# A change to a kernel

A Trainium2 kernel in raw Bass. Each change is traced through the code before it is run; then its result is given, and at the end why.

## The inputs

From the reference program:

~~~python
D_MODEL = 1024
BATCH = 1
SEQ = 128
DEPTH = 1
DEC_BATCH = 1
DEC_SEQ = 512
PAST_LEN = 128
GRID_W = 64
POOL_WIDTH = 512
POOL_GROUPS = 4
POOL_GROUP_DIM = POOL_WIDTH // POOL_GROUPS
POOL_WINDOWS = (2, 4, 8, 16)
N_RET_HEADS = 4
RET_DK = 128
RET_DV = 256
RET_QK_WIDTH = N_RET_HEADS * RET_DK
RET_V_WIDTH = N_RET_HEADS * RET_DV
IN_WIDTH = POOL_WIDTH + 2 * RET_QK_WIDTH + 2 * RET_V_WIDTH
RET_CHUNK = 128
N_BRANCHES = 2
N_EXPERTS = 16
EXPERT_FF = 2816
EC_CAPACITY_FACTOR = 2
ROPE_BASE = 10000.0
EPS = 1e-6
kernel_name = "hybrid_pool_retention_ec_moe_diffusion_step"
_drawn_inputs = setup_inputs
def setup_inputs(seed: int = 0) -> dict:
    key = jax.random.key(seed)
    ks = jax.random.split(key, 26)
    f32 = jnp.float32
    nrm = lambda k, shape, s: jax.random.normal(k, shape, f32) * s
    gamma0 = 1.0 - 2.0 ** (-5.0 - np.arange(N_RET_HEADS, dtype=np.float32))
    decay_init = jnp.asarray(np.log(-np.log(gamma0)).astype(np.float32))
    return {
        "x_prompt": nrm(ks[0], (BATCH, SEQ, D_MODEL), 1.0),
        "x_sample": nrm(ks[1], (DEC_BATCH, DEC_SEQ, D_MODEL), 1.0),
        "c": nrm(ks[2], (DEC_BATCH, D_MODEL), 1.0),
        "state_ret": nrm(ks[3], (DEC_BATCH, DEPTH, 2, N_RET_HEADS, RET_DK, RET_DV), 1.0),
        "c_ctx": nrm(ks[4], (D_MODEL,), 1.0),
        "w_ada": nrm(ks[5], (DEPTH, D_MODEL, 6 * D_MODEL), 0.5 * D_MODEL ** -0.5),
        "b_ada": nrm(ks[6], (DEPTH, 6 * D_MODEL), 0.02),
        "norm1_g": 1.0 + nrm(ks[7], (DEPTH, D_MODEL), 0.02),
        "w_in": nrm(ks[8], (DEPTH, D_MODEL, IN_WIDTH), D_MODEL ** -0.5),
        "w_pool": nrm(ks[9], (DEPTH, POOL_GROUPS, POOL_GROUP_DIM, POOL_GROUP_DIM), POOL_GROUP_DIM ** -0.5),
        "pool_scale": 1.0 + nrm(ks[10], (DEPTH, POOL_WIDTH), 0.02),
        "w_pool_out": nrm(ks[11], (DEPTH, POOL_WIDTH, D_MODEL), POOL_WIDTH ** -0.5),
        "ret_decay": decay_init[None, None, :] + nrm(ks[12], (DEPTH, 2, N_RET_HEADS), 0.05),
        "ret_gn_g": 1.0 + nrm(ks[13], (DEPTH, RET_V_WIDTH), 0.02),
        "w_ret_out": nrm(ks[14], (DEPTH, RET_V_WIDTH, D_MODEL), RET_V_WIDTH ** -0.5),
        "w_branch_gate": nrm(ks[15], (DEPTH, D_MODEL, N_BRANCHES * D_MODEL), D_MODEL ** -0.5),
        "b_branch_gate": nrm(ks[16], (DEPTH, N_BRANCHES * D_MODEL), 0.02),
        "w_out": nrm(ks[17], (DEPTH, D_MODEL, D_MODEL), D_MODEL ** -0.5),
        "norm2_g": 1.0 + nrm(ks[18], (DEPTH, D_MODEL), 0.02),
        "w_router": nrm(ks[19], (DEPTH, D_MODEL, N_EXPERTS), D_MODEL ** -0.5),
        "w_exp_gate": nrm(ks[20], (DEPTH, N_EXPERTS, D_MODEL, EXPERT_FF), D_MODEL ** -0.5),
        "w_exp_up": nrm(ks[21], (DEPTH, N_EXPERTS, D_MODEL, EXPERT_FF), D_MODEL ** -0.5),
        "w_exp_down": nrm(ks[22], (DEPTH, N_EXPERTS, EXPERT_FF, D_MODEL), EXPERT_FF ** -0.5),
        "final_norm_g": 1.0 + nrm(ks[23], (D_MODEL,), 0.02),
    }
def setup_inputs(seed=0):
    import zlib
    import numpy as np
    out = dict(_drawn_inputs(seed))
    spreads = {}
    factors = {'pool_scale': 8.0,
     'ret_gn_g': 8.0,
     'b_branch_gate': 8.0,
     'norm2_g': 8.0,
     'final_norm_g': 2.907}
    for name, (base, spread) in spreads.items():
        noise = np.random.default_rng([zlib.crc32(name.encode()), seed]).standard_normal(out[name].shape)
        drawn = base * np.exp(spread * noise) if base else spread * noise
        out[name] = __import__('jax').numpy.asarray(drawn.astype(out[name].dtype))
    for name, factor in factors.items():
        out[name] = (out[name] * factor).astype(out[name].dtype)
    return out
~~~

## The kernel

This version passes the check below. Parts that the changes do not touch are left out, as marked.

~~~python
import numpy as np
import concourse.bass as bass
from concourse import mybir
from contextlib import ExitStack
F32 = mybir.dt.float32
F32R = mybir.dt.float32r
I32 = mybir.dt.int32
U32 = mybir.dt.uint32
ALU = mybir.AluOpType
ACT = mybir.ActivationFunctionType
AX = mybir.AxisListType
P = 128
D = 1024
KT = D // P
L_S, L_P = 512, 128
NS = L_S // P
NT = NS + 1
T = L_S + L_P
# ... lines 19 to 24 left out
NE = 16
FF = 2816
C_S, C_P = 2 * L_S // NE, 2 * L_P // NE
# ... lines 28 to 41 left out
FH = FF // 2
Q = P // 4
NX = 3
FC = FH // 4
# ... lines 46 to 52 stand in the diff
UP_BANK = (5, 6, 7)
FN = FC // 2
STEP = (("g", 0), ("d", 0), ("g", 1), ("d", 1), ("g", 2), ("d", 2), ("d", 3), ("g", 3), ("u", 0), ("u", 1), ("u", 2), ("u", 3))
POS = {piece: t for t, piece in enumerate(STEP)}
# ... lines 57 to 61 left out
AHEAD = 6
SPARE_END = L_P + Q - C_P
# ... lines 64 to 124 left out
    on = [[("on", h - 1, u)] if h else [] for u in range(3)]
# ... lines 126 to 132 left out
    for kind in ("q", "k"):
# ... lines 134 to 157 left out
    for kind in ("q", "k"):
# ... lines 159 to 164 left out
    for lt in ORDER:
# ... lines 166 to 173 left out
class Plan:
    def __init__(self, units, banks):
        self.at = {u: i for i, (u, _) in enumerate(units)}
        self.engine = [e for _, e in units]
        self.banks = banks
        self.n = len(units)
    def bank(self, u):
# ... lines 181 to 199 left out
def build(nc, x_prompt, x_sample, c, state_ret, c_ctx, w_ada, b_ada, norm1_g, w_in, w_pool, pool_scale,
# ... lines 201 to 203 left out
    with ctx:
        base = 16512
        def at(name, offset, shape, dt=F32):
            return nc.alloc_sbuf_tensor_at(name, shape, dt, offset=base + offset)
        A, X, CC, RT, HT, M0 = 0, 45056, 65536, 116736, 141312, 174080
# ... lines 209 to 258 left out
        small = misc("small", [P, 64])
        wr_sb = misc("wr_sb", [P, KT, NE])
        wp_sb = misc("wp_sb", [P, 4, P])
        dead = place[0]
# ... lines 263 to 284 left out
        ring = [at(f"ring{i}", o, [P, PIECE]) for i, o in enumerate(
# ... lines 286 to 302 left out
        top_v = at("top_v", dead + 30816, [NE, NX * Q])
        top_i = at("top_i", dead + 31200, [NE, CAP], U32)
        top_f = at("top_f", dead + 31584, [NE, NX * Q])
        x_g, xs_t = at("x_g", dead, [P, NX, DC]), at("xs_t", dead + 3072, [P, NX, KT * Q])
# ... lines 307 to 328 stand in the diff
        gate_p = at("gate_p", dead + 30496, [P, FTH, Q // 2])
        low, high, minus_high = kpow[:, 4:5], kpow[:, 5:6], kpow[:, 6:7]
        def unit(u):
            both = xu_a[:, :, 2 * u:2 * u + 2, :] if u < 8 else xu_b[:, :, 2 * u - 16:2 * u - 14, :]
# ... lines 333 to 335 left out
        bank = [ctx.enter_context(nc.psum_tensor(f"bank{i}", [P, 512], F32)) for i in range(8)]
        ada_ps = bank[7]
        h2_dram = nc.dram_tensor("h2_scratch", (T + Q - C_P, D), F32, kind="Internal").ap()
        acc_dram = nc.dram_tensor("acc_scratch", (T + Q - C_P, D), F32, kind="Internal").ap()
        h2_rows, acc_rows, ys_rows, yp_rows = (
            d.rearrange("t (c w) -> (t c) w", c=4) for d in (h2_dram, acc_dram, y_sample[0], y_prompt[0]))
        ada_dram = nc.dram_tensor("ada_scratch", (96, P), F32, kind="Internal").ap()
        def sem(name):
            return ctx.enter_context(nc.semaphore(name))
# ... lines 345 to 354 left out
        s_x2, s_fg = sem("s_x2done"), sem("s_fg")
        s_ms, s_sqrt, s_rstd, s_xn = sem("s_ms"), sem("s_sqrt"), sem("s_rstd"), sem("s_xn")
# ... lines 357 to 364 left out
        s_state, s_outst, s_stdma = sem("s_state"), sem("s_outst"), sem("s_stdma")
        s_mv, s_osq, s_on = sem("s_mv"), sem("s_osq"), sem("s_on")
# ... lines 367 to 373 stand in the diff
        s_mixfree = sem("s_mixfree")
        dve_step, act_step = sem("dve_step"), sem("act_step")
        s_sh2, s_lg = sem("s_sh2"), sem("s_lg")
        wo_full, wo_read = sem("wo_full"), sem("wo_read")
        s_h2, s_h2w, s_acc = sem("s_h2"), [sem(f"s_h2w{i}") for i in range(NT)], sem("s_acc")
        s_rmax, s_rexp, s_aff = sem("s_rmax"), sem("s_rexp"), sem("s_aff")
# ... lines 380 to 385 stand in the diff
        s_up2, s_upt, x_dve, x_act, s_xn2 = (sem(n) for n in ("s_up2", "s_upt", "x_dve", "x_act", "s_xn2"))
        s_hold = sem("s_hold")
        s_topp, s_xp, s_gath0 = sem("s_topp"), sem("s_xp"), sem("s_gath0")
# ... lines 389 to 394 stand in the diff
            r0 = SPARE_END + lt * P if lt < NS else 0
            return slice(r0, r0 + P)
# ... lines 397 to 414 left out
        def landed(n):
# ... lines 416 to 419 left out
        def load_vectors(eng, first, last):
            row = 0
            for i, v in enumerate((c[0], c_ctx, norm1_g[0], norm2_g[0], ret_gn_g[0], pool_scale[0],
                                   b_branch_gate[0], b_ada[0])):
                n = v.shape[0] // P
                if first <= i < last:
                    dst, landed = (cond_rows[row:row + n, :], s_cond) if i < 2 else (vec_rows[row - 16:row - 16 + n, :], s_vec)
# ... lines 427 to 430 left out
        def _(sp):
# ... lines 432 to 454 left out
            for n in range(11, len(BLOCKS)):
# ... lines 456 to 460 left out
                else:
                    sp.wait_ge(w_lo_done, NTH[left])
# ... lines 463 to 465 left out
            def gate_up(s, slot, up, i, e, half, ahead):
                sp.wait_ge(e_used, s + 1)
                src = (w_exp_gate, w_exp_up)[up][0, ahead:NE][expert_at(e)].rearrange("a (p k) f -> p (a k) f", k=KT)\
                    [:, 2 * i:2 * i + 2, (1 - half) * FH:(2 - half) * FH]
                sp.dma_start(ring[slot][:, 0:2 * FH].rearrange("p (k f) -> p k f", f=FH), src).then_inc(e_landed[slot], 16)
            def down(s, slot, i, e, half):
                sp.wait_ge(e_used, s + 1)
                src = w_exp_down[0, expert_at(e), (1 - half) * FH:(2 - half) * FH, :].rearrange("a (p f) d -> p (a f d)", f=FTH)\
                    [:, DOWN_AT[i] * D:(DOWN_AT[i] + DOWN_N[i]) * D]
                sp.dma_start(ring[slot][:, 0:DOWN_N[i] * D], src).then_inc(e_landed[slot], 16)
            def step(s, e, half, e_down):
                for t in range(RING):
                    slot = (FIRST + t) % RING
                    if half and t == EARLY - FIRST:
                        for lt in range(NT):
                            sp.wait_ge(s_h2w[lt], 16)
                    kind, i = STEP[t]
                    if kind == "d":
                        down(s + t, slot, i, e_down, 1 - half)
# ... lines 485 to 502 stand in the diff
        def _(pool):
# ... lines 504 to 517 left out
            ):
                pool.dma_start(dst, src).then_inc(s_const, 16)
# ... lines 520 to 618 left out
            for d in (h2_dram, acc_dram):
                pool.dma_start(d[L_P:SPARE_END, :], x_prompt[0, 0:Q - C_P, :]).then_inc(s_spare, 16)
# ... lines 621 to 627 left out
                pool.dma_start(x2[:, lt, :], x_dram(lt)).then_inc(s_x2in[lt], 16)
# ... lines 629 to 645 stand in the diff
            for cnd in range(2):
                for q in range(4):
                    pool.dma_start(g2_q[q * Q:(q + 1) * Q, cnd, :].rearrange("p (j q) -> p j q", j=2),
                                   ada_row(5, cnd)[:, 2 * q:2 * q + 2, :].to_broadcast([Q, 2, P])).then_inc(s_g2, 16)
# ... lines 650 to 661 stand in the diff
            hold()
            def expert(e):
# ... lines 664 to 668 left out
                pool.wait_ge(e_rows, NX * e + NX)
# ... lines 670 to 674 left out
            pool.wait_ge(e_comb, STEPS)
            pool.dma_start(fg_b[:], final_norm_g.rearrange("(a n) -> a n", a=1).to_broadcast([P, D])).then_inc(s_fg, 16)
            for q in range(4):
# ... lines 678 to 692 stand in the diff
            src = tr(("t", kind, lt))
            dst = (q_t if kind == "q" else k_t)[:, :, lt * P:(lt + 1) * P]
            nc.scalar.activation(dst, src[:, :].rearrange("p (a b) -> p a b", a=H), ACT.Copy).then_inc(tr_read["act"], 1)
        def on_t(h, u, tr):
            n = 2 if u < 2 else 1
            src = tr(("on", h, u))[:, 0:n * DV].rearrange("p (t a b) -> p a t b", t=n, a=2)
            dst = o_t[:, 2 * h:2 * h + 2, 2 * u * P:(2 * u + n) * P].rearrange("p a (t b) -> p a t b", t=n)
            nc.scalar.activation(dst, src, ACT.Copy).then_inc(tr_read["act"], 1)
        @block.scalar
        def _(act):
            steps = [0]
            def tick(ins):
                steps[0] += 1
                ins.then_inc(act_step, 1)
                act.wait_ge(act_step, steps[0])
            load_vectors(act, 0, 8)
            def split(nth):
# ... lines 710 to 712 left out
                act.wait_ge(*landed(INDEX[b]))
# ... lines 714 to 857 left out
            for b in MAIN:
# ... lines 859 to 866 left out
                for cc in range(4 if kind == "po" else 2):
                    for f in range(2):
# ... lines 869 to 890 left out
                        elif kind in ("sr", "sp"):
# ... lines 892 to 895 left out
                            dst, b0 = (mix, 8) if kind == "sr" else (sig_p, 0)
# ... lines 897 to 953 left out
            def evictions(r):
# ... lines 955 to 966 left out
                for c in range(4):
                    rows = slice(c * Q, c * Q + Q // 2)
                    nc.scalar.activation(silu_g[rows, 2, :], bank[1][rows, 0:FC], ACT.Copy).then_inc(e_evict, 1)
# ... lines 970 to 974 left out
            def up_copy(r):
                act.wait_ge(e_used, RING * r + RING + FIRST + RING)
                nc.scalar.activation(silu_g[:, 2, :], bank[UP_BANK[2]][:, 0:FC], ACT.Copy).then_inc(s_up2, 1)
            def even_step(e):
# ... lines 979 to 985 left out
                for j in range(2):
                    ins = nc.scalar.activation(xs_t[:, 2, :].rearrange("p (k t) -> p k t", t=Q)[:, :, j * Q // 2:(j + 1) * Q // 2],
                                               half, ACT.Copy)
                ins.then_inc(e_xt, 2)
            def odd_step(e):
# ... lines 991 to 1000 stand in the diff
                even_step(e)
                odd_step(e)
            evictions(STEPS - 2)
            silu(STEPS - 2)
# ... lines 1005 to 1024 stand in the diff
            def tick(ins):
                steps[0] += 1
                ins.then_inc(dve_step, 1)
                dve.wait_ge(dve_step, steps[0])
# ... lines 1029 to 1131 left out
            def rotate(s):
                kind, lt = "qk"[s // NT], s % NT
                dve.wait_ge(acc_read["act"], ACT_READ[kind, lt])
                if kind == "q":
                    if lt >= 2:
                        dve.wait_ge(tr_full, TR.full(("t", "q", lt - 2)))
                    dst = q_rope[:, lt % 2, :]
                else:
                    dst = k_n[:, lt, :]
# ... lines 1141 to 1198 left out
            def moments(h, u):
                tiles = range(2 * u, min(2 * u + 2, NT))
# ... lines 1201 to 1205 left out
                for lt in tiles:
                    done = s_mv
                    if u < 2:
                        steps[0] += 1
                        done = dve_step
# ... lines 1211 to 1325 left out
            def softmax(group, lo, n):
# ... lines 1327 to 1332 left out
                dve.wait_ge(s_rexp, group + 1)
                tick(nc.vector.reduce_sum(a, rows, AX.X))
                tick(nc.vector.reciprocal(b, a))
                nc.vector.tensor_tensor(rows, rows, b.unsqueeze(2).to_broadcast([P, n, NE]), ALU.mult).then_inc(s_aff, 1)
            def top_k(group, cap, c0):
                dve.wait_ge(tr_read["act"], TR_ACT["af", group, 0])
# ... lines 1339 to 1352 left out
            residual(2)
            second_norm(2)
# ... lines 1355 to 1360 stand in the diff
            own = ident[0:NE, NE - 1:NE]
            nc.vector.tensor_scalar(top_v[:, CAP:], top_v[:, C_S:CAP], own, None, ALU.mult)
            nc.vector.scalar_tensor_tensor(out=top_f[:, CAP:], in0=top_f[:, C_S:CAP], scalar=own,
                                           in1=edge[0:NE, 4, :], op0=ALU.mult, op1=ALU.add).then_inc(s_topp, 1)
# ... lines 1365 to 1370 stand in the diff
                nc.vector.tensor_copy(gate_all[:, :, x0:x1].rearrange("p e x -> p x e"), src).then_inc(gate_out, 1)
            def transpose_rows(x, dst=xs_t):
                return nc.vector.transpose(dst[:, x, :].rearrange("p (k t) -> p k t", k=KT),
                                           x_g[:, x, :].rearrange("p (r k) -> p k r", k=KT))
# ... lines 1375 to 1381 stand in the diff
            softmax(1, 0, NS)
            top_k(0, C_S, 0)
            dve.wait_ge(s_top, CAP // 8)
            nc.vector.tensor_copy(top_f[:, 0:C_S], top_i[:, 0:C_S]).then_inc(s_top, 1)
            lists(0, 0, 2, e_idx, s_idx)
# ... lines 1387 to 1393 stand in the diff
                ins.then_inc(s_xn2, 1)
# ... lines 1395 to 1404 left out
            def piece_sums(r, i, first, last):
                slot = (FIRST + POS["g", i]) % RING
                dve.wait_ge(e_landed[slot], 16 * r + (16 if slot >= FIRST else 32))
                w = ring[slot][:, 0:2 * FH].rearrange("p (k c n f) -> p k c n f", k=2, c=4, n=2)
                for j in range(first, last):
                    k, n, kk, nn, sign = SUMS[j]
                    nc.vector.tensor_tensor(sums[:, (N_SUM * i + j) % SUM_SLOTS], w[:, k, :, n, :], w[:, kk, :, nn, :],
                                            ALU.add if sign > 0 else ALU.subtract).then_inc(sums_done, 1)
            def gate_done(r, i):
                dve.wait_ge(e_used, RING * r + RING + FIRST + POS["g", i] + 1)
# ... lines 1415 to 1425 left out
            def combine(r):
# ... lines 1427 to 1453 left out
                nc.vector.tensor_tensor(gate_p[:], turned[:, :, 0:Q // 2], turned[:, :, Q // 2:], ALU.add).then_inc(e_comb, 1)
            def hidden(r, out):
                for x in range(2):
# ... lines 1457 to 1459 left out
                    nc.vector.tensor_tensor(hid[:, x, :], silu_g[:, x, :], bank[UP_BANK[x]][:, 0:FC], ALU.mult).then_inc(e_mul, 1)
                for x in range(2):
                    dve.wait_ge(e_mul, 2 * r + x + 4)
                    nc.vector.transpose(out[:, :, x * Q:(x + 1) * Q],
                                        hid[:, x, :].rearrange("p (r f) -> p f r", f=FTH)).then_inc(e_hid, 1)
# ... lines 1465 to 1469 left out
                nc.vector.tensor_tensor(out[:, :, 2 * Q:].rearrange("p f (j t) -> p f j t", j=2),
                                        turned.rearrange("p f (j t) -> p f j t", j=2),
# ... lines 1472 to 1478 stand in the diff
            tick(nc.vector.tensor_tensor(first, part[0], part[1], ALU.add))
            tick(nc.vector.tensor_tensor(first, first, part[2], ALU.add))
            tick(nc.vector.tensor_tensor(first, first, part[3], ALU.add))
# ... lines 1482 to 1486 left out
            dve.wait_ge(s_acc, 16 * NT)
# ... lines 1488 to 1490 left out
            def products(i):
                for x in range(NX):
                    dve.wait_ge(e_silu if x < 2 else e_comb, x % 2 + 1)
                    nc.vector.tensor_tensor(hid[:, x, :], silu_g[:, x, :], bank[UP_BANK[x]][:, 0:FC], ALU.mult).then_inc(e_mul, 1)
            def hidden_transpose(i, out):
                for x in range(NX):
                    dve.wait_ge(e_mul, NX * i + x + 1)
                    nc.vector.transpose(out[:, :, x * Q:(x + 1) * Q],
                                        hid[:, x, :].rearrange("p (r f) -> p f r", f=FTH)).then_inc(e_hid, 1)
            def scaled(dst, x):
                return nc.vector.scalar_tensor_tensor(
# ... lines 1502 to 1508 stand in the diff
                    scaled(out_rows[:, x, :], x).then_inc(e_out, 1)
            def rows_second(e):
                nc.vector.tensor_copy(idx_scatter[:].unsqueeze(1), idx_all[:, expert_at(e), :]).then_inc(e_idx, 1)
                for x in range(NX):
                    scaled(hid[:, x, 0:DC], x).then_inc(e_out, 1)
                for x in range(NX):
                    dve.wait_ge(e_out, 2 * NX * e + NX + x + 1)
                    nc.vector.tensor_tensor(out_rows[:, x, :], out_rows[:, x, :], hid[:, x, 0:DC], ALU.add).then_inc(e_rows, 1)
            def down_done(r):
                dve.wait_ge(e_used, RING * r + RING + FIRST + POS["d", 3] + 1)
            def even_step(e):
                nc.vector.tensor_copy(idx_gather[:].unsqueeze(1), idx_all[:, expert_at(e + 1), :]).then_inc(e_idx, 1)
# ... lines 1521 to 1529 left out
            def odd_step(e):
# ... lines 1531 to 1533 left out
                dve.wait_ge(e_rows, NX * e + NX)
                combine(2 * e + 1)
# ... lines 1536 to 1545 stand in the diff
            products(0)
            hidden_transpose(0, hid_t)
            with dve.Fori(0, NE - 1) as e:
                even_step(e)
                odd_step(e)
            done = 2 * NX * (NE - 1)
            step_sums(STEPS - 2)
            down_done(STEPS - 2)
# ... lines 1554 to 1581 stand in the diff
            def acc(u):
# ... lines 1583 to 1594 left out
            def ada(b):
                n = INDEX["ada", b]
                pe.wait_ge(*landed(n))
# ... lines 1598 to 1867 left out
            def router(i):
                lt = ORDER[i]
                pe.wait_ge(tr_read["act"], TR_READ_H2[lt])
                for k in range(KT):
                    ins = mm(bank[LG_BANK[lt]][:, lt * NE:(lt + 1) * NE], h2_t[:, i % 2, k * P:(k + 1) * P], wr_sb[:, k, :],
                             start=k == 0, stop=k == KT - 1)
                    if i == 3 and k == 0:
                        ins.then_inc(e_used, EARLY - 3)
                ins.then_inc(s_lg, 1)
            def aff_transpose(group, tiles):
                pe.wait_ge(s_aff, 2 - group)
                o = tr(("af", group, 0))
                for lt in tiles:
                    ins = transpose(o[0:NE, (lt % NS) * P:(lt % NS + 1) * P], aff[:, lt, :])
                    if lt == 0:
                        ins.then_inc(e_used, RING - EARLY)
                ins.then_inc(tr_full, 1)
            def spread(unit, top, tiles):
                o = tr(unit)
                for x in tiles:
                    for c in range(4):
# ... lines 1889 to 1901 stand in the diff
                pe.wait_ge(w_lo_done, NTH["wo", j])
                for i in range(2):
                    if j == 0:
                        wo_banks(i)
                    for kk in range(2):
                        if i == 0:
                            pe.wait_ge(s_glo, 24 + 2 * (2 * j + kk + 1))
                        for z in range(3):
                            for c in range(2):
# ... lines 1911 to 1913 left out
                                elif j == 3 and kk == 1 and z + i + c == 0:
                                    ins.then_inc(e_used, 1)
# ... lines 1916 to 1938 left out
            h2_transpose(4)
# ... lines 1940 to 1947 stand in the diff
                prompt_rows(t)
            def keep_warm(n):
                for i in range(n):
                    mm(bank[3][0:Q, 0:P], ident[:, 0:Q], ident[:, 0:P], start=True, stop=True)
# ... lines 1952 to 1958 stand in the diff
                w = ring[slot][:, 0:DOWN_N[i] * D].rearrange("p (f d) -> p f d", d=D)
                for j in range(DOWN_N[i]):
                    f = DOWN_AT[i] + j
                    for x in range(NX):
                        for c in range(4):
                            ins = mm(bank[5 + x // 2][c * Q:(c + 1) * Q, x % 2 * DC:(x % 2 + 1) * DC],
                                     hid_t[:, f, x * Q:(x + 1) * Q], w[:, j, c * DC:(c + 1) * DC],
                                     start=f == 0 and x != 1, stop=f == FTH - 1, skip_group_check=True)
                ins.then_inc(e_used, 1)
            def gate(r, i, slot):
# ... lines 1969 to 1980 left out
                ins.then_inc(e_used, 1)
            def up(i, slot):
                w = ring[slot][:, 0:2 * FH].rearrange("p (k f) -> p k f", f=FH)
                for x in range(NX) if i else reversed(range(NX)):
                    for kk in range(2):
                        k = 2 * i + kk
                        for c in range(4):
                            ins = mm(bank[UP_BANK[x]][c * Q:(c + 1) * Q, 0:FC], xs_t[:, x, k * Q:(k + 1) * Q],
                                     w[:, kk, c * FC:(c + 1) * FC], start=k == 0, stop=k == KT - 1)
                    if i == 3 and x < 2:
# ... lines 1991 to 1998 stand in the diff
                    kind, i = STEP[t]
# ... lines 2000 to 2006 left out
                    if (kind, i) == ("u", 0):
                        pe.wait_ge(e_xt, r + 2)
                        pe.wait_ge(e_out, NX * r + NX)
                    pe.wait_ge(e_landed[slot], 16 * r + (16 if slot >= FIRST else 32))
                    if kind == "g":
                        gate(r, i, slot)
                    elif kind == "d":
# ... lines 2014 to 2021 stand in the diff
                w = ring[slot][:, 0:DOWN_N[i] * D].rearrange("p (f d) -> p f d", d=D)
                for j in range(DOWN_N[i]):
                    f = DOWN_AT[i] + j
                    for c in range(4):
# ... lines 2026 to 2046 stand in the diff
           + [(k, 0, T, 2 * k + 2) for k in range(2, KT)])
# ... lines 2048 to 2088 left out
~~~

## The check

Each version is built for the chip and then run in the instruction-level simulator with its race detector on. The run must end, and the outputs must be finite and agree with the reference within bounds. A version can fail by a data race, a semaphore race, a deadlock, NaN or inf, wrong values, a read of memory that it has not written, or a refusal by the build. The simulator fills memory that was never written with NaN and refuses most reads of bytes that still belong to an earlier tile. The race detector takes semaphore waits and drains, with what follows from them, as order. Queue order serves between TensorE's matmuls and transposes, except in the row-tile case below; on another engine it does not order a compute instruction's write after an earlier compute instruction's read, whatever the distance. It also counts as data races, when nothing orders them, two engines on one PSUM bank and 32-partition quadrant, reads included; two matmuls from different row tiles of one tiling mode into one bank and quadrant; and two Pool instructions in which different Q7 cores both read or both write the same 16 partitions, the cores being counted from each operand's start partition. A wait on an engine's compute instruction covers its earlier compute instructions. Most reads of SBUF or PSUM bytes last written under another tensor's name are refused, padding included.

## Change 1, to the kernel above

~~~diff
--- before.py
+++ after.py
@@ -46,7 +46,11 @@
 DC = D // 4
 RING = 12
 STEPS = 2 * NE
-FIRST = 8
+FIRST = 6
+EARLY_PIECES = (("g", 0), ("g", 1), ("u", 0), ("u", 1), ("u", 2), ("u", 3), ("g", 2), ("g", 3))
+Y_ORDER = (4, 0, 1, 2, 3)
+ROW_ORDER = (2, 0, 1)
+NI = 6
 PIECE = 3 * D
 DOWN_AT, DOWN_N = (0, 3, 6, 9), (3, 3, 3, 2)
 EARLY = 9
@@ -307,22 +311,23 @@
         silu_g, hid = at("silu_g", dead + 6144, [P, NX, FC]), at("hid", dead + 10368, [P, NX, FC])
         hid_t, hid_last = at("hid_t", dead + 14592, [P, FTH, NX * Q]), at("hid_last", dead + 18816, [P, FTH, NX * Q])
         g2_q, out_rows = at("g2_q", dead + 23040, [P, 2, DC]), at("out_rows", dead + 25088, [P, NX, DC])
-        idx_all = at("idx_all", dead + 31968, [P, NE, NX], I32)
+        idx_all = at("idx_all", dead + 32544, [P, NE, NI], I32)
         gate_all = at("gate_all", dead + 32160, [P, NE, NX])
         gate_cur = at("gate_cur", dead + 32352, [P, NX])
-        idx_gather = at("idx_gather", dead + 32384, [P, NX], I32)
-        idx_scatter = at("idx_scatter", dead + 32416, [P, NX], I32)
+        idx_gather = at("idx_gather", dead + 32384, [P, NI], I32)
+        idx_scatter = at("idx_scatter", dead + 32416, [P, NI], I32)
         warm_idx, warm_rows = at("warm_idx", dead + 32448, [16, 1], I32), at("warm_rows", dead + 25856, [16, P])
         fg_b = at("fg_b", A + 36864, [P, D])
-        assert dead + 32544 <= 229344 - base, dead
+        assert dead + 32928 <= 229344 - base, dead
         y_tile = at("y_tile", A + 40960, [P, NT, D])
         y_sq = at("y_sq", dead + 6144, [P, D])
         fg_q = at("fg_q", dead + 28160, [P, DC])
         same_row = at("same_row", dead + 31232, [P, P])
         idx_last = at("idx_last", dead + 32480, [P, 2], I32)
         sums = at("sums", A + 36864, [P, SUM_SLOTS, 4, FN])
+        extra = [at(f"extra{i}", A + 36864 + 12288 * i, [P, PIECE]) for i in range(2)]
         own_low = at("own_low", A + 59392, [P, 2, FN])
-        xu_a, xu_b = at("xu_a", 12288 + 8192, [P, KT // 2, 16, Q // 2]), at("xu_b", 98304 + 11264, [P, KT // 2, 4, Q // 2])
+        xu_a, xu_b = at("xu_a", 98304 + 8192, [P, KT // 2, 16, Q // 2]), at("xu_b", 122880 + 11264, [P, KT // 2, 4, Q // 2])
         xs_n = at("xs_n", 171008, [P, NX, KT * Q])
         v_pair, own_sum, v_back = (at(n, dead + 18816 + 1408 * i, [P, 2, FN]) for i, n in enumerate(("v_pair", "own_sum", "v_back")))
         v_both = at("v_both", dead + 29184, [P, FN])
@@ -367,7 +372,7 @@
         s_adar, s_adaw, s_bc = sem("s_adar"), sem("s_adaw"), sem("s_bc")
         s_gsil, s_gmul, s_ghi, s_glo = sem("s_gsil"), sem("s_gmul"), sem("s_ghi"), sem("s_glo")
         acc_read["state"], acc_read["product"] = s_state, s_gmul
-        s_outr = sem("s_outr")
+        s_outr, s_outp = sem("s_outr"), sem("s_outp")
         s_last, s_row, s_rsq, s_rsum, s_rroot, s_rfin = (sem(n) for n in ("s_last", "s_row", "s_rsq", "s_rsum", "s_rroot", "s_rfin"))
         s_pool, s_pooled = sem("s_pool"), sem("s_pooled")
         s_x2in = [sem(f"s_x2in{i}") for i in range(NT)]
@@ -380,6 +385,7 @@
         s_top, s_idx = sem("s_top"), sem("s_idx")
         e_landed = [sem(f"e_landed{i}") for i in range(RING)]
         e_used = sem("e_used")
+        x_landed, e_extra = [sem("x_landed0"), sem("x_landed1")], sem("e_extra")
         e_silu, e_mul, e_hid, e_xt, e_rows = (sem(n) for n in ("e_silu", "e_mul", "e_hid", "e_xt", "e_rows"))
         s_spare = sem("s_spare")
         sums_done, e_comb, e_evict, e_pair, e_up = (sem(n) for n in ("sums_done", "e_comb", "e_evict", "e_pair", "e_up"))
@@ -389,6 +395,8 @@
         e_out, e_idx, e_gath, s_g2 = sem("e_out"), sem("e_idx"), sem("e_gath"), sem("s_g2")
         s_warm, s_zero, s_eps, s_fin, s_y, s_out = sem("s_warm"), sem("s_zero"), sem("s_eps"), [sem(f"s_fin{i}") for i in range(NT)], sem("s_y"), sem("s_out")
         block = ctx.enter_context(nc.Block())
+        def early_piece(t):
+            return (ring[t], e_landed[t]) if t < FIRST else (extra[t - FIRST], x_landed[t - FIRST])
         def x_dram(lt):
             return x_sample[0, lt * P:(lt + 1) * P, :] if lt < NS else x_prompt[0]
         def scratch_rows(lt):
@@ -485,18 +493,19 @@
                     else:
                         gate_up(s + t, slot, int(kind == "u"), i, e, half, 1 - half)
             for t in range(FIRST):
-                gate_up(t, t, t // 4, t % 4, 0, 0, 0)
+                gate_up(t, t, int(EARLY_PIECES[t][0] == "u"), EARLY_PIECES[t][1], 0, 0, 0)
             with sp.Fori(0, NE - 1) as e:
                 step(2 * RING * e + FIRST, e, 1, e)
                 step(2 * RING * e + FIRST + RING, e, 0, e)
             step(2 * RING * (NE - 1) + FIRST, NE - 1, 1, NE - 1)
             for i in range(4):
-                down(STEPS * RING - 4 + i, FIRST + i, i, NE - 1, 1)
-            for lt in range(NT):
-                sp.wait_ge(s_y, lt + 1)
+                down((STEPS - 1) * RING + FIRST + i, FIRST + i, i, NE - 1, 1)
+            for j, lt in enumerate(Y_ORDER):
+                sp.wait_ge(s_y, j + 1)
                 dst = y_sample[0, lt * P:(lt + 1) * P, :] if lt < NS else y_prompt[0]
-                sp.dma_start(dst, y_tile[:, lt, :]).then_inc(s_out, 16)
-            sp.wait_ge(s_out, 16 * NT)
+                sp.dma_start(dst, y_tile[:, lt, :]).then_inc(s_out if lt < NS else s_outp, 16)
+            sp.wait_ge(s_out, 16 * NS)
+            sp.wait_ge(s_outp, 16)
             sp.wait_ge(s_outr, 16 * NX)
             sp.wait_ge(s_stdma, 16 * 2 * H)
         @block.gpsimd
@@ -629,17 +638,28 @@
             def gather_rows(idx, x, landed):
                 pool.indirect_dma_start(x_g[:, x, :], None, h2_rows, bass.IndirectOffsetOnAxis(idx[:, x:x + 1], 0))\
                     .then_inc(landed, 16)
+            def prompt_slots(c):
+                return slice(c * Q, c * Q + C_P)
+            def gather_prompt(idx, source):
+                for c in range(4):
+                    pool.indirect_dma_start(x_g[prompt_slots(c), 2, :], None, source,
+                                            bass.IndirectOffsetOnAxis(idx[0:C_P, 2 + c:3 + c], 0)).then_inc(e_gath, 16)
             for i, lt in enumerate(ORDER):
                 if i == NT - 1:
                     pool.wait_ge(s_spare, 32)
                     pool.wait_ge(s_h2w[NS], 16)
                     pool.wait_ge(tr_read["dve"], TR_DVE["ix", 1, 0])
-                    pool.indirect_dma_start(x_g[:, 2, :], None, h2_rows[0:4 * SPARE_END],
-                                            bass.IndirectOffsetOnAxis(idx_all[:, 0, 2:3], 0)).then_inc(e_gath, 16)
+                    gather_prompt(idx_all[:, 0, :], h2_rows[0:4 * SPARE_END])
                 pool.wait_ge(s_h2, 2 * i + 2)
                 pool.dma_start(acc_dram[scratch_rows(lt), :], x2[:, lt, :]).then_inc(s_acc, 16)
                 pool.dma_start(h2_dram[scratch_rows(lt), :], h2[:, i % 2, :]).then_inc(s_h2w[lt], 16)
             pool.wait_ge(s_acc, 16 * NT)
+            for t in range(FIRST, 8):
+                dst, landed = early_piece(t)
+                i = EARLY_PIECES[t][1]
+                pool.dma_start(dst[:, 0:2 * FH].rearrange("p (k f) -> p k f", f=FH),
+                               w_exp_gate[0, 0].rearrange("(p k) f -> p k f", k=KT)[:, 2 * i:2 * i + 2, FH:2 * FH])\
+                    .then_inc(landed, 16)
             for lt in range(NT):
                 pool.wait_ge(s_h2w[lt], 16)
             pool.wait_ge(tr_full, TR.full(("h2", ORDER[-1], 1)))
@@ -650,12 +670,16 @@
             def hold():
                 nc.gpsimd.tensor_tensor(small[:, 62:64], kpow[:, 0:2], kpow[:, 0:2], ALU.add).then_inc(s_hold, 1)
             def gather(idx):
-                for x in range(NX):
+                for x in range(2):
                     gather_rows(idx, x, e_gath)
+                gather_prompt(idx, h2_rows)
             def scatter():
-                for x in range(NX):
+                for x in range(2):
                     pool.indirect_dma_start(acc_rows, bass.IndirectOffsetOnAxis(idx_scatter[:, x:x + 1], 0), out_rows[:, x, :],
                                             None, compute_op=ALU.add).then_inc(s_acc, 16)
+                for c in range(4):
+                    pool.indirect_dma_start(acc_rows, bass.IndirectOffsetOnAxis(idx_scatter[0:C_P, 2 + c:3 + c], 0),
+                                            out_rows[prompt_slots(c), 2, :], None, compute_op=ALU.add).then_inc(s_acc, 16)
             pool.wait_ge(e_idx, 1)
             gather_rows(idx_all[:, 0, :], 0, s_gath0)
             gather_rows(idx_all[:, 0, :], 1, e_gath)
@@ -678,15 +702,19 @@
                 pool.dma_start(fg_q[q * Q:(q + 1) * Q, :],
                                final_norm_g.rearrange("(a n) -> a n", a=4)[q:q + 1, :].to_broadcast([Q, DC])).then_inc(s_fg, 16)
             pool.wait_ge(e_xt, 2 * NE)
-            pool.wait_ge(s_acc, 16 * NT + 16 * NX * (NE - 1))
-            for lt in range(NT):
-                pool.dma_start(y_tile[:, lt, :], acc_dram[scratch_rows(lt), :]).then_inc(s_fin[lt], 16)
+            pool.wait_ge(s_acc, 16 * NT + 16 * NI * (NE - 1))
             for x in range(NX):
                 pool.indirect_dma_start(x_g[:, x, :], None, acc_rows, bass.IndirectOffsetOnAxis(idx_all[:, NE - 1, x:x + 1], 0))\
                     .then_inc(e_gath, 16)
-            pool.wait_ge(s_out, 16 * NT)
-            for x in range(NX):
-                pool.wait_ge(s_rfin, x + 1)
+            pool.wait_ge(e_landed[FIRST + 3], 16 * STEPS)
+            for lt in Y_ORDER:
+                pool.dma_start(y_tile[:, lt, :], acc_dram[scratch_rows(lt), :]).then_inc(s_fin[lt], 16)
+            for j, x in enumerate(ROW_ORDER):
+                if j == 0:
+                    pool.wait_ge(s_outp, 16)
+                else:
+                    pool.wait_ge(s_out, 16 * NS)
+                pool.wait_ge(s_rfin, j + 1)
                 rows, idx = (ys_rows, idx_last[:, x:x + 1]) if x < 2 else (yp_rows, idx_all[:, NE - 1, x:x + 1])
                 pool.indirect_dma_start(rows, bass.IndirectOffsetOnAxis(idx, 0), out_rows[:, x, :], None).then_inc(s_outr, 16)
         def qk_t(kind, lt, tr):
@@ -991,10 +1019,10 @@
                 evictions(2 * e + 1)
                 silu(2 * e + 1)
                 up_copy(2 * e + 1)
-            act.wait_ge(e_used, RING + 3)
+            act.wait_ge(e_used, RING + 1)
             act.wait_ge(e_xt, 2)
             unit_copies(None, xs_t)
-            act.wait_ge(e_used, RING + 4)
+            act.wait_ge(e_extra, 2)
             for x in range(NX):
                 nc.scalar.activation(silu_g[:, x, :], bank[x][:, 0:FC], ACT.Silu).then_inc(e_silu if x < 2 else e_comb, 1)
             with act.Fori(0, NE - 1) as e:
@@ -1005,20 +1033,34 @@
             up_copy(STEPS - 2)
             nc.scalar.activation(small[:, 60:61], small[:, 46:47], ACT.Sqrt).then_inc(s_sqrt, 1)
             act.wait_ge(e_hid, NX * STEPS)
-            for lt in range(NT):
+            def y_root(j):
+                lt = Y_ORDER[j]
                 act.wait_ge(s_fin[lt], 16)
                 nc.scalar.activation(y_sq[:], y_tile[:, lt, :], ACT.Square, accum_out=small[:, lt:lt + 1])\
                   .then_inc(act_step, 1)
-                act.wait_ge(act_step, NT + lt + 1)
+                act.wait_ge(act_step, NT + j + 1)
                 nc.scalar.activation(small[:, 16 + lt:17 + lt], small[:, lt:lt + 1], ACT.Sqrt, bias=small[:, 46:47],
                                      scale=1.0 / D).then_inc(s_sqrt, 1)
-            for x in range(NX):
-                act.wait_ge(s_row, x + 1)
-                nc.scalar.activation(y_sq[:, x * DC:(x + 1) * DC], out_rows[:, x, :], ACT.Square,
+            def row_square(j):
+                x = ROW_ORDER[j]
+                act.wait_ge(s_row, j + 1)
+                nc.scalar.activation(hid[:, x, 0:DC], out_rows[:, x, :], ACT.Square,
                                      accum_out=small[:, 5 + x:6 + x]).then_inc(s_rsq, 1)
-                act.wait_ge(s_rsum, x + 1)
+            def row_root(j):
+                x = ROW_ORDER[j]
+                act.wait_ge(s_rsum, j + 1)
                 nc.scalar.activation(small[:, 8 + x:9 + x], bank[UP_BANK[x]][:, 0:1], ACT.Sqrt, bias=small[:, 46:47],
                                      scale=1.0 / D).then_inc(s_rroot, 1)
+            row_square(0)
+            row_square(1)
+            row_root(0)
+            y_root(0)
+            row_square(2)
+            row_root(1)
+            y_root(1)
+            row_root(2)
+            for j in range(2, NT):
+                y_root(j)
         @block.vector
         def _(dve):
             steps = [0]
@@ -1355,6 +1397,7 @@
             softmax(0, NS, 1)
             residual(3)
             second_norm(3)
+            nc.vector.memset(x_g[:, 2, :], 0.0)
             top_k(1, C_P, C_S)
             dve.wait_ge(s_top, C_P // 8)
             tick(nc.vector.tensor_copy(top_f[:, C_S:CAP], top_i[:, C_S:CAP]))
@@ -1365,6 +1408,8 @@
             def lists(group, x0, x1, index_out, gate_out):
                 src = tr(("ix", group, 0))[:, x0 * NE:x1 * NE].rearrange("p (x e) -> p x e", e=NE)
                 base = kpow[:, 2 + (group == 0):3 + (group == 0)]
+                for c in range(1, 4) if group else ():
+                    nc.vector.tensor_scalar(idx_all[:, :, 2 + c], src[:, 0, :], 4.0, float(c), ALU.mult, ALU.add)
                 nc.vector.tensor_scalar(idx_all[:, :, x0:x1].rearrange("p e x -> p x e"), src, 4.0, base,
                                         ALU.mult, ALU.add).then_inc(index_out, 1)
                 src = tr(("ga", group, 0))[:, x0 * NE:x1 * NE].rearrange("p (x e) -> p x e", e=NE)
@@ -1375,7 +1420,7 @@
             residual(4)
             lists(1, 2, 3, tr_read["dve"], tr_read["dve"])
             second_norm(4)
-            dve.wait_ge(e_gath, 16)
+            dve.wait_ge(e_gath, 64)
             tick(transpose_rows(2))
             own_x = xs_t[:, 2, :].rearrange("p (k t) -> p k t", k=KT)
             nc.vector.tensor_copy(own_x[:, :, Q // 2:], own_x[:, :, 0:Q // 2]).then_inc(s_xp, 1)
@@ -1387,7 +1432,7 @@
             src = tr(("ix", 0, 0))[:, 0:2 * NE].rearrange("p (x e) -> p x e", e=NE)[:, :, NE - 1]
             nc.vector.tensor_scalar(idx_last[:], src, 4.0, kpow[:, 2:3], ALU.mult, ALU.add)
             def x_transpose(e):
-                dve.wait_ge(e_gath, 16 * NX * e + 32)
+                dve.wait_ge(e_gath, 16 * NI * e + 80 - 16 * NI)
                 dve.wait_ge(e_xt, 2 * e)
                 for x in range(NX):
                     ins = transpose_rows(x, xs_n)
@@ -1472,7 +1517,7 @@
                                         gate_p[:].unsqueeze(2).to_broadcast([P, FTH, 2, Q // 2]), ALU.mult).then_inc(e_hid, 1)
             dve.wait_ge(s_gath0, 16)
             transpose_rows(0)
-            dve.wait_ge(e_gath, 32)
+            dve.wait_ge(e_gath, 80)
             transpose_rows(1).then_inc(e_xt, 2)
             part = [ident[:, c * Q:(c + 1) * Q] for c in range(4)]
             first = same_row[:, 0:Q]
@@ -1502,7 +1547,7 @@
                     out=dst, in0=bank[5 + x // 2][:, x % 2 * DC:(x % 2 + 1) * DC], scalar=gate_cur[:, x:x + 1],
                     in1=g2_q[:, x // 2, :], op0=ALU.mult, op1=ALU.mult)
             def rows_first(e):
-                dve.wait_ge(s_acc, 16 * NT + 16 * NX * e)
+                dve.wait_ge(s_acc, 16 * NT + 16 * NI * e)
                 nc.vector.tensor_copy(gate_cur[:].unsqueeze(1), gate_all[:, expert_at(e), :]).then_inc(s_idx, 1)
                 dve.wait_ge(s_idx, e + 2)
                 for x in range(NX):
@@ -1536,10 +1581,11 @@
                 next_sums(2 * e + 2)
                 piece_sums(2 * e + 2, 1, 0, 2)
                 hidden(2 * e + 1, hid_t)
-            dve.wait_ge(e_used, RING + 3)
+            dve.wait_ge(e_used, RING + 1)
             nc.vector.memset(unit(V5)[:, :, Q // 2:], 0.0)
             nc.vector.memset(unit(V6)[:, :, 0:Q // 2], 0.0)
             unit_sums(xs_t, 1)
+            dve.wait_ge(e_extra, 2)
             next_sums(0)
             piece_sums(0, 1, 0, 2)
             dve.wait_ge(e_used, RING + FIRST)
@@ -1554,28 +1600,39 @@
             rows_first(NE - 1)
             combine(STEPS - 2)
             hidden(STEPS - 2, hid_last)
-            dve.wait_ge(s_fg, 16 * 5)
-            for lt in range(NT):
-                dve.wait_ge(s_sqrt, 2 * NT + 1 + lt + 1)
+            def y_scale(j):
+                lt = Y_ORDER[j]
+                dve.wait_ge(s_sqrt, 2 * NT + 1 + j + 1)
                 tick(nc.vector.reciprocal(small[:, 24 + lt:25 + lt], small[:, 16 + lt:17 + lt]))
                 nc.vector.scalar_tensor_tensor(out=y_tile[:, lt, :], in0=y_tile[:, lt, :], scalar=small[:, 24 + lt:25 + lt],
                                                in1=fg_b[:], op0=ALU.mult, op1=ALU.mult).then_inc(s_y, 1)
-            dve.wait_ge(e_gath, 16 * NX * NE + 32)
+            def row_sum(j):
+                x = ROW_ORDER[j]
+                dve.wait_ge(s_last, j + 1)
+                nc.vector.scalar_tensor_tensor(out=hid[:, x, 0:DC], in0=bank[x][:, 0:DC], scalar=gate_cur[:, x:x + 1],
+                                               in1=g2_q[:, x // 2, :], op0=ALU.mult, op1=ALU.mult).then_inc(e_out, 1)
+                dve.wait_ge(e_rows, NX * (NE - 1) + x + 1)
+                dve.wait_ge(e_out, done + NX + j + 1)
+                nc.vector.tensor_tensor(out_rows[:, x, :], out_rows[:, x, :], hid[:, x, 0:DC], ALU.add).then_inc(s_row, 1)
+            def row_scale(j):
+                x = ROW_ORDER[j]
+                dve.wait_ge(s_rroot, j + 1)
+                tick(nc.vector.reciprocal(small[:, 11 + x:12 + x], small[:, 8 + x:9 + x]))
+                nc.vector.scalar_tensor_tensor(out=out_rows[:, x, :], in0=out_rows[:, x, :], scalar=small[:, 11 + x:12 + x],
+                                               in1=fg_q[:], op0=ALU.mult, op1=ALU.mult).then_inc(s_rfin, 1)
+            dve.wait_ge(s_fg, 16 * 5)
+            dve.wait_ge(e_gath, 16 * NI * (NE - 1) + 80 + 16 * NX)
             for x in range(NX):
                 dve.wait_ge(e_out, done + x + 1)
                 nc.vector.tensor_tensor(out_rows[:, x, :], out_rows[:, x, :], x_g[:, x, :], ALU.add).then_inc(e_rows, 1)
             dve.wait_ge(e_hid, NX * STEPS)
-            for x in range(NX):
-                dve.wait_ge(s_last, x + 1)
-                nc.vector.scalar_tensor_tensor(out=hid[:, x, 0:DC], in0=bank[x][:, 0:DC], scalar=gate_cur[:, x:x + 1],
-                                               in1=g2_q[:, x // 2, :], op0=ALU.mult, op1=ALU.mult).then_inc(e_out, 1)
-                dve.wait_ge(e_rows, NX * (NE - 1) + x + 1)
-                dve.wait_ge(e_out, done + NX + x + 1)
-                nc.vector.tensor_tensor(out_rows[:, x, :], out_rows[:, x, :], hid[:, x, 0:DC], ALU.add).then_inc(s_row, 1)
-                dve.wait_ge(s_rroot, x + 1)
-                tick(nc.vector.reciprocal(small[:, 11 + x:12 + x], small[:, 8 + x:9 + x]))
-                nc.vector.scalar_tensor_tensor(out=out_rows[:, x, :], in0=out_rows[:, x, :], scalar=small[:, 11 + x:12 + x],
-                                               in1=fg_q[:], op0=ALU.mult, op1=ALU.mult).then_inc(s_rfin, 1)
+            for j in range(NX):
+                row_sum(j)
+            row_scale(0)
+            for j in range(NT):
+                y_scale(j)
+            row_scale(1)
+            row_scale(2)
         @block.tensor
         def _(pe):
             mm = nc.tensor.matmul
@@ -1889,13 +1946,14 @@
                         ins = mm(o[c * Q:(c + 1) * Q, x * NE:(x + 1) * NE], top[:, x * Q:(x + 1) * Q], ident[0:NE, 0:NE],
                                  start=True, stop=True)
                 ins.then_inc(tr_full, 1)
-            def gate_up(up, i, slot, tiles):
-                w = ring[slot][:, 0:2 * FH].rearrange("p (k f) -> p k f", f=FH)
+            def gate_up(t, tiles):
+                kind, i = EARLY_PIECES[t]
+                w = early_piece(t)[0][:, 0:2 * FH].rearrange("p (k f) -> p k f", f=FH)
                 for kk in range(2):
                     k = 2 * i + kk
                     for x in tiles:
                         for c in range(4):
-                            ins = mm(bank[UP_BANK[x] if up else x][c * Q:(c + 1) * Q, 0:FC], xs_t[:, x, k * Q:(k + 1) * Q],
+                            ins = mm(bank[UP_BANK[x] if kind == "u" else x][c * Q:(c + 1) * Q, 0:FC], xs_t[:, x, k * Q:(k + 1) * Q],
                                      w[:, kk, c * FC:(c + 1) * FC], start=k == 0, stop=k == KT - 1)
                 return ins
             for j in range(4):
@@ -1940,8 +1998,8 @@
             router(4)
             aff_transpose(0, range(NS))
             def prompt_rows(t):
-                pe.wait_ge(e_landed[t], 16)
-                gate_up(t // 4, t % 4, t, (2,))
+                pe.wait_ge(early_piece(t)[1], 16)
+                gate_up(t, (2,))
             pe.wait_ge(wo_read, 2 * NT)
             pe.wait_ge(s_xp, 1)
             for t in range(AHEAD):
@@ -1952,7 +2010,7 @@
             pe.wait_ge(s_top, CAP // 8 + 1)
             spread(("ix", 0, 0), top_f, (0, 1))
             spread(("ga", 0, 0), top_v, (0, 1))
-            for t in range(AHEAD, FIRST):
+            for t in range(AHEAD, 8):
                 keep_warm(1 + t - AHEAD)
                 prompt_rows(t)
             def down(i, slot):
@@ -1991,8 +2049,8 @@
                         ins.then_inc(e_up, 1)
                 ins.then_inc(e_used, 1)
             pe.wait_ge(e_xt, 1)
-            for t in range(FIRST):
-                gate_up(t // 4, t % 4, t, (0, 1)).then_inc(e_used, 1)
+            for t in (0, 1, 6, 7, 2, 3, 4, 5):
+                gate_up(t, (0, 1)).then_inc(e_used if t < FIRST else e_extra, 1)
             with pe.Fori(0, STEPS - 1) as r:
                 for t in range(RING):
                     slot = (FIRST + t) % RING
@@ -2014,8 +2072,9 @@
                         down(i, slot)
                     else:
                         up(i, slot)
-            def row_sums(x):
-                pe.wait_ge(s_rsq, x + 1)
+            def row_sums(j):
+                x = ROW_ORDER[j]
+                pe.wait_ge(s_rsq, j + 1)
                 mm(bank[UP_BANK[x]][:, 0:1], same_row[:], small[:, 5 + x:6 + x], start=True, stop=True).then_inc(s_rsum, 1)
             def down_last(x, i):
                 slot = FIRST + i
@@ -2026,21 +2085,17 @@
                         ins = mm(bank[x][c * Q:(c + 1) * Q, 0:DC], hid_last[:, f, x * Q:(x + 1) * Q],
                                  w[:, j, c * DC:(c + 1) * DC], start=f == 0, stop=f == FTH - 1)
                 return ins
-            for i in range(2):
+            for i in range(3):
                 pe.wait_ge(e_landed[FIRST + i], 16 * STEPS)
                 for x in range(NX):
                     if i == 0:
                         pe.wait_ge(e_hid, NX * (STEPS - 1) + x + 1)
                     down_last(x, i)
-            for x in range(NX):
-                for i in range(2, 4):
-                    if x == 0:
-                        pe.wait_ge(e_landed[FIRST + i], 16 * STEPS)
-                    ins = down_last(x, i)
-                    if x and i == 2:
-                        row_sums(x - 1)
-                ins.then_inc(s_last, 1)
-            row_sums(NX - 1)
+            pe.wait_ge(e_landed[FIRST + 3], 16 * STEPS)
+            for x in ROW_ORDER:
+                down_last(x, 3).then_inc(s_last, 1)
+            for j in range(NX):
+                row_sums(j)
 N_CONST = 6
 A1_SH, A1_SC = 256, 288
 H_UNITS = ([(0, 0, L_S, 1), (1, 0, L_S, 2), (0, L_S, T, 3), (1, L_S, T, 4)]
~~~

### Trace

1. Inventory, in diff order.
- Constants: `FIRST` 8 to 6, plus `EARLY_PIECES`, `Y_ORDER`, `ROW_ORDER`, `NI = 6`.
- Layout: `idx_all` widens to `[P, NE, NI]` at dead + 32544, the two index buffers widen, `extra` adds two 12288-byte buffers, and `xu_a`, `xu_b` move.
- Semaphores `s_outp`, `x_landed`, `e_extra` and the helper `early_piece` are new.
- SP: six early pieces, last down counts rewritten, y stores in `Y_ORDER`.
- Pool: the prompt gather and scatter become four 16-row DMAs each; pieces 6 and 7 load into `extra`; final loads, gathers and stores are reordered.
- Activation: waits `RING + 1` and `e_extra`; the tail is split into `y_root`, `row_square`, `row_root`.
- Vector: memset of `x_g[:, 2, :]`, three more index columns, new `e_gath` and `s_acc` counts, split tail.
- Tensor: early gate/up reordered, last down pieces reordered.

2. Space and index bytes. `idx_all` takes 16*6*4 = 384 bytes, 32544 to 32928, and the assert names 32928. `idx_gather` 32384 to 32408 and `idx_scatter` 32416 to 32440 stay below `warm_idx` at 32448. Column 2 comes from the base `tensor_scalar`, columns 3 to 5 from the new loop with `2 + c`. The three new writes precede the one carrying `then_inc(index_out, 1)`, and a wait on an engine's compute instruction covers its earlier compute instructions. Pool waits `TR_DVE["ix", 1, 0]` before reading them.

3. Prompt rows. `prompt_slots(c)` is partitions 32c to 32c+15; the other 16 rows of each quadrant are not gathered. Would a transpose of them read NaN? `memset(x_g[:, 2, :], 0.0)` writes them. The gathers follow it through the `lists` increment that Pool waits for. The first transpose waits `e_gath, 64` = 4*16, all four DMAs.

4. Early pieces. Slots 0 to 5 carry g0, g1, u0 to u3; g2 and g3 go to `extra`. `e_used` starts at 12 if the increments left out add 2; the printed parts are 1, `EARLY - 3` = 6 and `RING - EARLY` = 3. The later wait `RING + FIRST` = 18 equals 12 plus six pieces, so base 12 fits. Tensor order (0, 1, 6, 7, 2, ...) gives g0 at 13, g1 at 14, g2 and g3 on `e_extra` 1 and 2. The gate reader in Activation waits `e_extra, 2`; matmuls complete in program order, so g0 and g1 are also done.

5. Refill against `xu_a`. Slot 0 is refilled at t = 6, `(6 + 6) % 12` = 0, and `STEP[6]` is ("d", 3): two rows of D, 8192 bytes. `xu_a` sits 8192 bytes past 98304 and is 4*16*16*4 = 4096 bytes, the tail that d3 leaves free if 98304 is slot 0. The ring offsets are left out. The old pair fits the same rule: `FIRST` 8 put d3 in slot 2 and waited `RING + 3`; now slot 0 goes with `RING + 1`. `xu_b` takes 1024 bytes behind 11264, just past a gate piece's 2*1408*4 bytes.

6. `extra` spans A + 36864 to A + 61440, under `sums` and `own_low`. Does `next_sums` overwrite g2 or g3 while they are read? The added `dve.wait_ge(e_extra, 2)` stands before `next_sums(0)`. Its load overlaps x2-era bytes, and Pool waits `s_acc, 16 * NT` before issuing it.

7. `e_gath` counts. Start: four prompt DMAs give 64, `gather_rows(..., 1, e_gath)` gives 80; row 0 goes to `s_gath0`. Each loop gather issues 2 + 4 = 6 DMAs, 96. So the total once the gather of loop trip e has landed is 80 + 96(e + 1): 176 at e = 0, 848 at e = 7, 1424 + 96 = 1520 at e = 14.

8. What does `x_transpose` wait for? Before: `16 * NX * e + 32`; totals were 32 + 48(n) after n gathers. After: `16 * NI * e + 80 - 16 * NI` = 80 + 96(n - 1), with n the argument. The call is in omitted lines, so the argument must be pinned down. `idx_gather` in `even_step(e)` takes `expert_at(e + 1)`, and trip e has issued e + 1 gathers. The old wait, with argument e, would be 32 + 48e, short of the rows being transposed; with e + 2 it would never be met. Only e + 1 fits the passing code. The other wait agrees: `e_xt, 2 * e` with e + 1 is 2e + 2, the 2 from the prologue plus 2 per earlier trip.

9. New values with argument e + 1: trip 0 waits 80, already reached by the prologue gathers; trip 7 waits 752 against a need of 848; trip 14 waits 1424 against 1520. Each wait proves only the previous gather. The expression was rescaled for six DMAs, then lowered by one whole gather.

10. Does another wait order the gather before `transpose_rows(x, xs_n)`? `rows_first` waits `s_acc`, which counts scatters only. The `e_xt` wait covers the earlier expert's copies. Pool's `e_rows` wait is about Vector's rows. A DMA is proven landed by the full increment of its completion semaphore, as the Trainium skill's DMA page says, and no printed line in the loop makes Vector wait on the later value. The x_g writes by indirect DMA and Vector's reads are therefore unordered.

11. Remaining counts. `rows_first`: 16*5 + 96e matches six scatters. Pool's end wait, 80 + 16*6*15, matches too. The final `e_gath` wait, 96*15 + 80 + 48, matches the 15 loop gathers and three last ones; it confirms that n gathers mean 80 + 96n, against step 8's formula.

12. Tail. `Y_ORDER[0]` = 4 is the prompt tile, stored on `s_outp`; the row scatter for x = 2 waits `s_outp, 16`, the others `s_out, 64`. Row order on Activation (square 0, square 1, root 0, y 0, square 2, root 1, y 1, root 2) needs only three `s_row`, then `s_rsum`, all given before Vector's `row_scale(0)`. `y_scale(0)` follows `row_scale(0)`, which needs only `row_root(0)`. No cycle appears.

13. Weighing. The one fault found is the lowered threshold in `x_transpose`, met in the first loop trip, where a wait for 80 stands in for 176. The read of `x_g` against the in-flight gather is unordered, so the race detector should report it before any output is compared; stale rows would be the later consequence. The remaining doubt is the omitted call and any unseen extra wait. The forecast is a data race.

Verdict before the run: it fails with a data race (chance of passing: 6 in 100).

### Result

The version failed with a data race.

~~~text
RaceCondition: Single-core race (core 0)
READ(x_g_160) without proper synchronization with prior op WRITE(x_g_160) that updates e_gath to 96, but this READ only waited on e_gath >= 80. The prior op is SDMA packets on SWDGE queue 0 (qPoolDynamic) engines 0,1,2,3,4,5,6,7,8,9,10,11,12,13,14,15 (#65 on engine 0).
Prior Instruction I-882 :  PL DMACopy out=[dt.float32@x_g_160_set:[[768, 128], [1, 256]]] in=[dt.float32@h2_scratch_set:[[256, 2624], [1, 256]], dt.int32@idx_gather_171_set:[[6, 128], [1, 1]], R[Pool_last_index_880]] queue=qPoolDynamic mode=Copy oob_is_err=True cce_op=AluOpType.bypass single_packet=False ant_dge_precooked=False  update:S[e_gath]+=16
Current Instruction I-2838 : DVE StreamTranspose wait:S[e_xt]>=R[DVE_tmp_2835] out=[dt.float32@xs_n_187_set:[[768, 128], [1, 256]]] in=[dt.float32@x_g_160_set:[[768, 128], [1, 8], [8, 32]]] 
~~~

## Trying a fix

Step 9 already found this fault, with step 10 excluding another guard. The message's `e_gath` 80 is the trip-0 threshold. Its 96 is 80 + 16, the first DMA of that trip's `gather`. The repair must restore the omitted 96, so the wait becomes 176; the other printed `e_gath` counts already agree.

~~~diff
--- before.py
+++ after.py
@@ -1433,5 +1433,5 @@
             nc.vector.tensor_scalar(idx_last[:], src, 4.0, kpow[:, 2:3], ALU.mult, ALU.add)
             def x_transpose(e):
-                dve.wait_ge(e_gath, 16 * NI * e + 80 - 16 * NI)
+                dve.wait_ge(e_gath, 16 * NI * e + 80)
                 dve.wait_ge(e_xt, 2 * e)
                 for x in range(NX):
~~~

With likely argument e + 1 the wait is 176 in trip 0 and 1520 in trip 14, exactly the totals once that trip's six DMAs have landed, so all reads of `x_g` follow their writes. A higher wait could deadlock only if the argument were larger; the reported 80 fits argument 1. The final count 1568 stays right. The remaining risk is a fault hidden in the reordered tail or in the reuse of `extra`, which the first run may not have reached. Chance of passing: 90 in 100.

The patched version passed the check.

The run confirms that dropping `- 16 * NI` ends the reported race and that the whole program, the reordered tail included, passes the check; it was not run on a chip. The patch cures the fault: Vector now waits for the six DMAs whose rows it reads. It gives up no part of the change, only an overlap that was unsafe. The argument e + 1 was inferred from a left-out call, as the forecast's "likely" admits. The printed code shows no other place to mend.

## Why change 1 failed

The rule comes from the Trainium skill's page on DMA: data has landed only once the full semaphore increment has arrived. Before the change `16 * NX * e + 32` gave 32 + 48 at argument 1, the prologue's total plus all three DMAs of the new gather, and so protected the transposes. A chip would be exposed to the lowered wait too, since `transpose_rows` could take the previous expert's rows or a mixture. That outcome was not run.

The trace in hindsight. The trace's forecast of a data race was right. Steps 7 to 9 decided it, and their numbers hold.

Step 8 inferred the argument `e + 1` from a left-out call; the reported wait fits it, and so does the patched version, which passed.

Step 10 says `s_acc` "counts scatters only". That is false: it also counts the five `acc_dram` copies, hence `16 * NT` = 80, as step 11 uses. The conclusion stands, since `rows_first(e)` waits only for the copies and the scatters of earlier trips, all issued before trip e's gather.

Step 12 says that Activation's tail needs "only three `s_row`, then `s_rsum`, all given before Vector's `row_scale(0)`". That is also false: `y_root` waits for `s_fin` and `act_step` too, and the third `s_rsum` comes from Tensor after `row_square(2)`, which follows `y_root(0)`, so nothing puts it before `row_scale(0)`. The absence of a cycle stands, since `row_scale(0)` needs only the first `s_rroot`, and the patched version ran to its end.

Step 4's start of 12 for `e_used` and step 5's slot offsets rested partly on left-out lines. The patched version keeps both arrangements.

To carry over. When a change alters how many DMAs share a completion semaphore, recompute each wait on that semaphore as the total of all increments up to and including those of the DMAs it must cover. Compare that with the printed formula in the first trip and in a later one.
